# A change to a kernel

A Trainium2 kernel in raw Bass. Each change is traced through the code before it is run; then its result is given, and at the end why.

## The inputs

From the reference program:

~~~python
D_MODEL = 1024
BATCH = 1
SEQ = 512
DEPTH = 2
DEC_BATCH = 8
DEC_SEQ = 8
PAST_LEN = 512
PAGE_SIZE = 128
N_A_LAYERS = DEPTH // 2
N_B_LAYERS = DEPTH - N_A_LAYERS
HGRN_EXPAND = 128
HGRN_HEADS = D_MODEL // HGRN_EXPAND
HGRN_DK = HGRN_EXPAND
HGRN_DV = D_MODEL // HGRN_HEADS
HGRN_FD = HGRN_HEADS * HGRN_DK
HGRN_CHUNK = 64
FOX_HEAD_DIM = 64
FOX_HEADS = D_MODEL // FOX_HEAD_DIM
FOX_SCALE = FOX_HEAD_DIM ** -0.5
Q_BLOCK = 128
D_FF = ((8 * D_MODEL // 3 + 127) // 128) * 128
CONV_W = 3
EPS = 1e-6
kernel_name = "yoco_hgrn2_fox_convffn_step"
~~~

The reference program's inputs, by name, type and shape:

~~~text
x_prompt: float32 [1, 512, 1024]
x_sample: float32 [8, 8, 1024]
cache_k: float32 [40, 128, 16, 64]
cache_v: float32 [40, 128, 16, 64]
cache_logf: float32 [40, 128, 16]
state_hgrn: float32 [1, 8, 8, 128, 128]
state_conv: float32 [2, 8, 2, 2816]
page_table: int32 [8, 4]
norm_mix: float32 [2, 1024]
norm_ffn: float32 [2, 1024]
hgrn_w_in: float32 [1, 1024, 4096]
hgrn_lb_param: float32 [1, 1024]
hgrn_onorm: float32 [1, 128]
hgrn_w_o: float32 [1, 1024, 1024]
kv_norm: float32 [1024]
w_kvf: float32 [1024, 2064]
fox_b_f: float32 [16]
k_norm: float32 [64]
fox_w_qg: float32 [1, 1024, 2048]
q_norm: float32 [1, 64]
fox_w_o: float32 [1, 1024, 1024]
ffn_w_in: float32 [2, 1024, 5632]
ffn_conv_w: float32 [2, 3, 2816]
ffn_conv_b: float32 [2, 2816]
ffn_w_out: float32 [2, 2816, 1024]
~~~

## The kernel

This version passes the check below. Parts that the changes do not touch are left out, as marked.

~~~python
from contextlib import ExitStack
import concourse.bass as bass
from concourse import mybir
F32 = mybir.dt.float32
F32R = mybir.dt.float32r
BF16 = mybir.dt.bfloat16
U8 = mybir.dt.uint8
I32 = mybir.dt.int32
ALU = mybir.AluOpType
ACT = mybir.ActivationFunctionType
AX = mybir.AxisListType
P = 128
SEQ = 512
NSEQ = 8
DSEQ = 8
NS = NSEQ * DSEQ
T = SEQ + NS
HALF = T // 2
DT = 8
# ... lines 20 to 22 left out
CH = 128
NCH = SEQ // CH
PAGES = 4
EPS = 1e-6
LEVELS = [64, 32, 16, 8, 4, 2, 1]
SAMPLE_GRAM = {3: 0, 5: 5, 6: 6, 7: 7}
# ... lines 29 to 31 left out
B_MIX, B_WO0, B_FI0, B_FO0, B_KV, B_QG, B_WO1, B_FI1, B_FO1 = 0, 32, 40, 84, 108, 125, 141, 149, 193
# ... lines 33 to 52 left out
def build(nc, d):
    ctx = ExitStack()
    with ctx:
        def sb(name, shape, dt=F32):
            return ctx.enter_context(nc.sbuf_tensor(name, shape, dt))
        def sem(name):
            return ctx.enter_context(nc.semaphore(name))
# ... lines 60 to 86 left out
        mx = Region("mix")
        oh = mx("oh", [P, DT, T], F32R)
        ol = mx("ol", [P, DT, T], F32R)
        keep = mx("keep", [P, T])
        mean_head = mx("mean_head", [P, P])
        masks = mx("masks", [P, 8, P], U8, 1)
        blk = mx("blk", [P, 8])
        fr = mx("fr", [P, T]); fl = mx("fl", [P, T])
        qr = mx("qr", [P, T]); ql = mx("ql", [P, T])
        gr = mx("gr", [P, T]); gl = mx("gl", [P, T]); gate = mx("gate", [P, T])
        kd0 = fr
        b_ = mx("b", [P, 2, T]); k_ = mx("k", [P, 2, T]); q_ = mx("q", [P, 2, T])
        vT = mx("vT", [P, T])
# ... lines 100 to 107 stand in the diff
        osq = og
        ff = Region("ffn")
        gh = ff("gh", [P, FT, T], F32R)
        glo = ff("glo", [P, FT, T], F32R)
        UW = 2 + SEQ + NSEQ * (2 + DSEQ)
# ... lines 113 to 119 left out
        KT = kv("KT", [P, DT, T])
        Vt = kv("Vt", [P, NCH, 8 * P])
# ... lines 122 to 128 left out
        pg = kv("pg", [1, NSEQ * PAGES], I32)
        gate_log = kv("gate_log", [P, T])
        C = ssq
        t1 = Region("kvt", q_at)
        CL = t1("CL", [P, SEQ]); keep_c = t1("keep_c", [P, T])
# ... lines 134 to 140 left out
        Kd = t3("Kd", [P, DT, T])
        Vd = t3("Vd", [P, PAGES, 8 * P])
        neg_rep = t3("neg_rep", [P, P])
        bfc = t3("bfc", [P, 2 * P + NSEQ * NS], BF16, 2)
        assert t3.at <= x_at + 2 * DT * T * 4
        t4 = Region("att")
        QX = t4("QX", [P, 2, 2, SEQ])
        cX = t4("cX", [4, 2, SEQ], F32R)
        sel = t4("sel", [4, 2, P], F32R)
        Pr = t4("Pr", [P, 2, SEQ]); wide_at = t4.at; PT = t4("PT", [P, 2, NCH, P]); OT = t4("OT", [P, NCH, P])
        Qb = t4("Qb", [P, 8 * 144]); Pd = t4("Pd", [P, T]); PTd = t4("PTd", [P, PAGES + 1, P])
# ... lines 152 to 158 left out
        acc = ctx.enter_context(nc.psum_tensor("acc", [P, 2, 2, 512], F32))
        aux = ctx.enter_context(nc.psum_tensor("aux", [P, 4, 512], F32))
# ... lines 161 to 164 left out
        hi_done, lo_done, block_done, evac = sem("hi_done"), sem("lo_done"), sem("block_done"), sem("evac")
# ... lines 166 to 175 left out
        vT_ps, v_ok, vb_ok, kT_ps, kT_ok = [sem(n) for n in ("vT_ps", "v_ok", "vb_ok", "kT_ps", "kT_ok")]
# ... lines 177 to 184 left out
        ld_kv, pg_in, cl_in, fx_ok, fb_ok, fe_t, flf_ok, c16_ok, f_out, c_scan, rep_ps, c_ok, c_dram = [sem(n) for n in (
            "ld_kv", "pg_in", "cl_in", "fx_ok", "fb_ok", "fe_t", "flf_ok", "c16_ok", "f_out", "c_scan", "rep_ps", "c_ok", "c_dram")]
        gq_ok, kr_ok, ksq_ok, km_ps, kln_ok, krk_ok, kn_ok, v2_ok, v2_ps, vt_ok, z_set = [sem(n) for n in (
# ... lines 188 to 191 left out
        qx_ok, sc_ps, mx_ok, ex_ok, rc_ok, t_ps, pt_ok, pv_ps, ov_ok, u_ps, go_ok, ch_ok, cl_ok = [sem(n) for n in (
            "qx_ok", "sc_ps", "mx_ok", "ex_ok", "rc_ok", "t_ps", "pt_ok", "pv_ps", "ov_ok", "u_ps", "go_ok", "ch_ok", "cl_ok")]
        kd_in, vd_in, kn_in, qb_ok, cc_ok, d_ps, dmx_ok, dex_ok, drc_ok, dpn_ok, dt_ps, dpt_ok, dpv_ps, dgo_ok, zero_ok = [
            sem(n) for n in ("kd_in", "vd_in", "kn_in", "qb_ok", "cc_ok", "d_ps", "dmx_ok", "dex_ok", "drc_ok", "dpn_ok",
# ... lines 196 to 203 left out
        class Pos:
            def __init__(self, b0, i=0, step=0):
                assert step % RAW == 0
                self.b, self.slot, self.lap = b0 + step * i, b0 % RAW, b0 // RAW + (step // RAW) * i
        @block.sync
        def _(sp):
# ... lines 210 to 225 left out
            sp.dma_start(Z[:].rearrange("p a n -> p (a n)")[:, 0:8 * P], d["masks"]).then_inc(ld_mask, 16)
# ... lines 227 to 245 left out
            sp.wait_ge(block_done, B_KV)
# ... lines 247 to 256 left out
            for n in range(NSEQ):
                for j in range(PAGES):
                    sp.dma_start(CL[FOX * n:FOX * n + FOX, P * j:P * j + P], row_of(d["cache_f"], page(n, j)))\
                        .then_inc(cl_in, 16)
# ... lines 261 to 278 left out
            sp.wait_ge(block_done, B_QG)
# ... lines 280 to 285 left out
            sp.wait_ge(block_done, B_WO1)
# ... lines 287 to 293 left out
        def _(act):
            def hi(pos, width=1024):
                wait(act, block_done, pos.b - SPL + 1)
                act.wait_ge(w_in[pos.slot], 16 * pos.lap + 16)
                nc.scalar.activation(w_hi[:, pos.slot % SPL, 0:width], w_raw[:, pos.slot, 0:width], ACT.Copy)\
                    .then_inc(hi_done, 1)
# ... lines 300 to 306 left out
            def gain_hi(dst, m, g):
                nc.scalar.activation(tile_of(dst, m), tile_of(h, m), ACT.Copy, scale=col_of(gains, g + m)).then_inc(x_hi, 1)
            def stats(n):
                act.wait_ge(norm_ps, n + 1)
                nc.scalar.activation(halves(sq[:]), aux[:, 0:2, 0:HALF], ACT.Ln, bias=eps[:, 0:1]).then_inc(ln_done, 1)
# ... lines 312 to 326 left out
            def mixer(t, par, front, rec, tail):
                hd, td = t - 1, t - 2
                if front:
                    hi(Pos(1, t, 4))
# ... lines 331 to 339 left out
                if tail:
                    act.wait_ge(o_ps, td + 1)
                    nc.scalar.activation(osq[:, 0:SEQ], aux[:, 0, :], ACT.Square).then_inc(osq_ok, 1)
                    nc.scalar.activation(osq[:, SEQ:T], aux[:, 1, 0:NS], ACT.Square).then_inc(osq_ok, 1)
# ... lines 344 to 347 left out
                if tail:
                    act.wait_ge(on_ps, td + 1)
                    nc.scalar.activation(orr[:, 0:SEQ], aux[:, 3, :], ACT.Ln, bias=eps[:, 0:1]).then_inc(oln_ok, 1)
                    nc.scalar.activation(orr[:, SEQ:T], aux[:, 1, 64:64 + NS], ACT.Ln, bias=eps[:, 0:1]).then_inc(oln_ok, 1)
                    act.wait_ge(oln_ok, 2 * td + 2)
                    nc.scalar.activation(orr[:], orr[:], ACT.Exp, scale=-0.5).then_inc(orr_ok, 1)
                if front:
                    hi(Pos(2, t, 4))
                    softlog(fr, fl, fr_ok, f_t, t, b_ok, kd0_ok)
                if tail:
                    act.wait_ge(ogg_ok, td + 1)
                    nc.scalar.activation(tile_of(oh, td), og[:], ACT.Copy).then_inc(oh_ok, 1)
# ... lines 360 to 364 left out
                if rec:
                    act.wait_ge(vT_ps, hd + 1)
                    nc.scalar.activation(V[:], aux[:, 3, :].rearrange("p (c s) -> p c s", c=NCH), ACT.Copy).then_inc(v_ok, 1)
                    nc.scalar.activation(Vs[:], aux[0:NS, 2, 0:P], ACT.Copy).then_inc(v_ok, 1)
                if front:
                    hi(Pos(3, t, 4))
                if rec:
# ... lines 372 to 378 stand in the diff
                    rec_exp(hd, 4)
                if front:
                    hi(Pos(4, t, 4))
# ... lines 382 to 394 left out
            for m in range(DT):
                act.wait_ge(ld_h[m], 16)
                gain_hi(xh, m, G_MIX)
                if m == 0:
                    hi(Pos(0))
                square(m, m)
            hi(Pos(1))
            stats(0)
            def stage0():
                hi(Pos(2))
                softlog(fr, fl, fr_ok, f_t, 0)
                hi(Pos(3))
# ... lines 407 to 409 left out
                hi(Pos(4))
# ... lines 411 to 419 left out
            def ffn(layer, b_in, b_out, g_next, n_norm, h_base, s_base):
                n_h0 = h_base
                for m in range(DT):
                    hi(Pos(b_in - 8 + m + 1))
                    out_tile(m, n_h0 + m + 1, None, s_base + m, G_FFN + 8 * layer)
# ... lines 425 to 435 stand in the diff
                                     (a_[:, SEQ:T].rearrange("p (n t) -> p n t", n=NSEQ),
                                      u[:, 2 + SEQ:UW].rearrange("p (n t) -> p n t", n=NSEQ)[:, :, 2:])):
                        nc.scalar.activation(dst, src, ACT.Identity, scale=col_of(gains, cw + 2 * FT + f),
                                             bias=col_of(gains, G_CB + FT * layer + f)).then_inc(c0_ok, 1)
# ... lines 440 to 457 stand in the diff
                        act.wait_ge(h_ok, n_h0 + 8 + m + 1)
                        if g_next is not None:
                            if isinstance(i, int) and m == 0:
# ... lines 461 to 468 left out
            def key_norm(src, p, n):
# ... lines 470 to 472 left out
                nc.scalar.activation(halves(sq[:]), aux[:, 0:2, 0:HALF], ACT.Ln, bias=eps[:, 0:1]).then_inc(kln_ok, 1)
                wait(act, kn_ok, n)
                act.wait_ge(kln_ok, n + 1)
                nc.scalar.activation(sq[:], sq[:], ACT.Exp, scale=-0.5).then_inc(krk_ok, 1)
            def value_out(p, n):
                act.wait_ge(v2_ps, n + 1)
                nc.scalar.activation(Vt[:, :, bass.ds(P * p, P)], aux[:, 3, :].rearrange("p (c s) -> p c s", c=NCH), ACT.Copy)\
                    .then_inc(vt_ok, 1)
                nc.scalar.activation(Vst[0:NS, bass.ds(P * p, P)], aux[0:NS, 2, 0:P], ACT.Copy).then_inc(vt_ok, 1)
            hi(Pos(B_KV + 1))
# ... lines 483 to 489 left out
            def kv_pair(k, p, i, step, first):
                hi(Pos(B_KV + 2 + 2 * k, i, step))
                if not first:
                    value_out(p - 1, p - 1)
                gain_hi(x2h, p, G_MIX + DT)
                hi(Pos(B_KV + 3 + 2 * k, i, step))
                key_norm(KT, p, p)
# ... lines 497 to 523 left out
            def att(i, cur, prev):
                def ex(x):
# ... lines 526 to 528 left out
                    if not (isinstance(i, int) and n < 2):
                        act.wait_ge(t_ps, n - 1)
                    if not (isinstance(i, int) and n < 8):
# ... lines 532 to 534 left out
                def tcopy(x):
# ... lines 536 to 538 left out
                    if not (isinstance(i, int) and n < 2):
                        act.wait_ge(pv_ps, n - 1)
                    nc.scalar.activation(PT[:, x % 2, 0:tb + 1, :],
                                         T_ps[:, 0:P * (tb + 1)].rearrange("p (c s) -> p c s", c=tb + 1), ACT.Copy)\
                        .then_inc(pt_ok, 1)
                if prev:
                    act.wait_ge(dmx_ok, i)
                    if not (isinstance(i, int) and i < 2):
# ... lines 547 to 555 left out
                if prev:
                    act.wait_ge(dt_ps, i)
                    if not (isinstance(i, int) and i < 2):
                        act.wait_ge(dpv_ps, 2 * i - 2)
                    nc.scalar.activation(PTd[:, 0:PAGES, :], D_ps[:, 0, :].rearrange("p (c s) -> p c s", c=PAGES), ACT.Copy)\
                        .then_inc(dpt_ok, 1)
                    nc.scalar.activation(PTd[0:NS, PAGES, :], D_ps[0:NS, 1, 0:P], ACT.Copy).then_inc(dpt_ok, 1)
                if cur:
                    for x in range(2, 8):
                        tcopy(x - 2)
# ... lines 566 to 572 stand in the diff
                att(2 * i + 1, True, True)
            att(8, False, True)
            act.wait_ge(go_ok, 8)
            act.wait_ge(dgo_ok, 16)
            for p in range(DT):
                nc.scalar.activation(ah[:, p, :], GT[:, p, :], ACT.Copy).then_inc(ah_ok, 1)
            ffn(1, B_FI1, B_FO1, None, 3, 16, 24)
        @block.vector
        def _(dve):
            def lo(pos, width=1024):
                dve.wait_ge(hi_done, pos.b + 1)
                nc.vector.tensor_tensor(w_lo[:, pos.slot % SPL, 0:width], w_raw[:, pos.slot, 0:width],
                                        w_hi[:, pos.slot % SPL, 0:width].bitcast(F32), ALU.subtract).then_inc(lo_done, 1)
            def gain_lo(dst, src_hi, m, g, n):
                dve.wait_ge(x_hi, n + 1)
                nc.vector.scalar_tensor_tensor(out=tile_of(dst, m), in0=tile_of(h, m), scalar=col_of(gains, g + m),
                                               in1=tile_of(src_hi, m).bitcast(F32), op0=ALU.mult, op1=ALU.subtract)\
                    .then_inc(x_lo, 1)
            def scaled(dst, b, tp, done):
                dve.wait_ge(block_done, b + 1)
                nc.vector.tensor_tensor(halves(dst), acc[:, tp, :, 0:HALF], halves(rms[:]), ALU.mult).then_inc(done, 1)
# ... lines 594 to 597 left out
            def diff(hd, rp, j):
# ... lines 599 to 603 left out
                nc.vector.tensor_tensor(ev[:, :, 1, :], bv[:, :, 1, :], mid.to_broadcast([P, n, m]), ALU.subtract)
                nc.vector.tensor_tensor(ev[:, :, 0, :], mid.to_broadcast([P, n, m]), bv[:, :, 0, :], ALU.subtract)\
                    .then_inc(diff_ok, 1)
            def zed(hd, rp, j):
# ... lines 608 to 611 left out
                nc.vector.tensor_tensor(zv[:, :, 1, :], qv[:, :, 1, :], ev[:, :, 1, :], ALU.mult)
                nc.vector.tensor_tensor(zv[:, :, 0, :], kv[:, :, 0, :], ev[:, :, 0, :], ALU.mult).then_inc(z_ok, 1)
            def take(hd, g):
                wait(dve, gram_used, 8 * hd + g)
                dve.wait_ge(gram_ps, 8 * hd + g + 1)
# ... lines 617 to 623 stand in the diff
                hd, rp, td = t - 1, 1 - par, t - 2
                b0 = 4 * t
                def new_state(c):
                    dve.wait_ge(s1_ps, 2 * td + c + 1)
                    dve.wait_ge(s0_mul, td + 1)
                    s1 = S1[:, 4 * c:4 * c + 4]
                    nc.vector.tensor_tensor(s1, s1, aux[:, 2, :].rearrange("p (n v) -> p n v", n=4), ALU.add)\
                        .then_inc(s1_ok, 1)
                if front:
                    lo(Pos(1, t, 4))
                if rec:
# ... lines 635 to 638 left out
                    pb = b_[:, rp, 0:SEQ].rearrange("p (c s) -> p c s", c=NCH)
                    sbv = b_[:, rp, SEQ:T].rearrange("p (c s) -> p c s", c=NSEQ)
                    wait(dve, kT_ps, hd)
                    nc.vector.tensor_tensor(kd[:, 0:SEQ].rearrange("p (c s) -> p c s", c=NCH),
                                            pb[:, :, CH - 1:CH].to_broadcast([P, NCH, CH]), pb, ALU.subtract)
                    nc.vector.tensor_tensor(kd[:, SEQ:T].rearrange("p (c s) -> p c s", c=NSEQ),
                                            sbv[:, :, DSEQ - 1:DSEQ].to_broadcast([P, NSEQ, DSEQ]), sbv, ALU.subtract)\
# ... lines 646 to 650 left out
                    nc.vector.tensor_tensor(kd[:], kd[:], k_[:, rp], ALU.mult).then_inc(kd_ok, 1)
# ... lines 652 to 655 left out
                if rec:
                    dve.wait_ge(eb_ok, hd + 1)
                    wait(dve, o_ps, hd)
                    nc.vector.tensor_tensor(qd[:], q_[:, rp], eb[:], ALU.mult).then_inc(qd_ok, 1)
                    zed(hd, rp, 1)
                    diff(hd, rp, 2)
                if tail:
                    dve.wait_ge(orr_ok, td + 1)
                    g = gains[:, G_ON:G_ON + 1]
                    nc.vector.scalar_tensor_tensor(out=og[:, 0:SEQ], in0=aux[:, 0, :], scalar=g, in1=orr[:, 0:SEQ],
                                                   op0=ALU.mult, op1=ALU.mult).then_inc(og_ok, 1)
                    nc.vector.scalar_tensor_tensor(out=og[:, SEQ:T], in0=aux[:, 1, 0:NS], scalar=g, in1=orr[:, SEQ:T],
                                                   op0=ALU.mult, op1=ALU.mult).then_inc(og_ok, 1)
                    dve.wait_ge(og_ok, 2 * td + 2)
                    dve.wait_ge(gate_ok, td + 1)
                    nc.vector.tensor_tensor(og[:], og[:], gate[:], ALU.mult).then_inc(ogg_ok, 1)
# ... lines 672 to 684 left out
                if front:
                    logsig(fr, fl, f_t, lf_ok, t)
                    dve.wait_ge(lf_ok, t + 1)
                    nc.vector.tensor_tensor_scan(b_[:, par, :], keep[:], fl[:], 0.0, ALU.mult, ALU.add).then_inc(b_ok, 1)
# ... lines 689 to 699 left out
                if front:
                    lo(Pos(3, t, 4))
# ... lines 702 to 719 left out
                if front:
                    lo(Pos(4, t, 4))
                if rec:
# ... lines 723 to 727 left out
                    dv = aux[:, 3, :].rearrange("p (c v) -> p c v", c=NCH)
                    nc.vector.tensor_copy(S[:, 0], dv[:, 0]).then_inc(s_step, 1)
                    for c in range(1, NCH):
                        dve.wait_ge(s_step, 4 * hd + c)
                        nc.vector.scalar_tensor_tensor(out=S[:, c], in0=S[:, c - 1],
                                                       scalar=eb[:, CH * c + CH - 1:CH * c + CH],
                                                       in1=dv[:, c], op0=ALU.mult, op1=ALU.add).then_inc(s_step, 1)
                    take(hd, 7)
# ... lines 736 to 741 stand in the diff
                if m == 0:
                    lo(Pos(0))
            dve.wait_ge(rms_done, 1)
            dve.wait_ge(ld_const, 80)
            dve.wait_ge(ld_mask, 16)
            nc.vector.tensor_copy(masks[:].rearrange("p a n -> p (a n)"), Z[:].rearrange("p a n -> p (a n)")[:, 0:8 * P])\
# ... lines 748 to 756 left out
            def add_h(m, b, tp, n_h):
                dve.wait_ge(block_done, b + 1)
                nc.vector.tensor_tensor(halves(tile_of(h, m)), halves(tile_of(h, m)), acc[:, tp, :, 0:HALF], ALU.add)\
# ... lines 760 to 762 left out
            def ffn(layer, b_in, b_out, g_next, n_norm, h_base, x_base, t_in, t_out):
                for m in range(DT):
                    lo(Pos(b_in - 8 + m + 1))
                    add_h(m, b_in - 8 + m, (t_in - 8 + m) % 2, h_base + m + 1)
                    gain_lo(xl, xh, m, G_FFN + 8 * layer, x_base + m)
                lo(Pos(b_in + 1))
                dve.wait_ge(rms_done, n_norm + 1)
# ... lines 770 to 781 stand in the diff
                    wait(dve, c2_ok, 2 * n)
                    nc.vector.tensor_tensor(u[:, 2:2 + HALF], acc[:, tp, 0, 0:HALF], rms[:, 0:HALF], ALU.mult)
                    nc.vector.tensor_tensor(u[:, 2 + HALF:2 + SEQ], acc[:, tp, 1, 0:SEQ - HALF], rms[:, HALF:SEQ], ALU.mult)
                    us = u[:, 2 + SEQ:UW].rearrange("p (n t) -> p n t", n=NSEQ)
                    nc.vector.tensor_tensor(us[:, :, 2:], acc[:, tp, 1, SEQ - HALF:HALF].rearrange("p (n t) -> p n t", n=NSEQ),
                                            rms[:, SEQ:T].rearrange("p (n t) -> p n t", n=NSEQ), ALU.mult).then_inc(u_ok, 1)
                    dve.wait_ge(u_ok, n + 1)
                    nc.vector.sem_inc(evac, 1)
                    lo(Pos(b_in + 2 * k + 2, i, 4))
                    cw = G_CW + 3 * FT * layer
                    dve.wait_ge(c0_ok, 2 * n + 2)
                    dve.wait_ge(ubuf_ok, n + 1)
                    at = a_[:, SEQ:T].rearrange("p (n t) -> p n t", n=NSEQ)
                    for j in (1, 0):
                        w = col_of(gains, cw + FT * j + f)
                        nc.vector.scalar_tensor_tensor(out=a_[:, 0:SEQ], in0=u[:, j:j + SEQ], scalar=w, in1=a_[:, 0:SEQ],
                                                       op0=ALU.mult, op1=ALU.add)
                        nc.vector.scalar_tensor_tensor(out=at, in0=us[:, :, j:j + DSEQ], scalar=w, in1=at,
# ... lines 800 to 805 stand in the diff
                    dve.wait_ge(prod_ok, n + 1)
# ... lines 807 to 821 stand in the diff
                        add_h(m, b_out + 3 * m + 2, (t_out + m4) % 2, h_base + 8 + m + 1)
                        if g_next is not None:
                            gain_lo(xl, xh, m, g_next, x_base + 8 + m)
# ... lines 825 to 831 left out
            def key_gain(dst, p, n, g):
                dve.wait_ge(krk_ok, n + 1)
                nc.vector.scalar_tensor_tensor(out=tile_of(dst, p), in0=tile_of(dst, p), scalar=g, in1=sq[:],
                                               op0=ALU.mult, op1=ALU.mult).then_inc(kn_ok, 1)
            lo(Pos(B_KV + 1))
            dve.wait_ge(rms_done, 3)
            dve.wait_ge(block_done, B_KV + 1)
            dve.wait_ge(ld_kv, 64)
            nc.vector.tensor_scalar(gq[:], gains[:, G_Q:G_Q + 1], 0.125, None, ALU.mult).then_inc(gq_ok, 1)
            nc.vector.memset(Vst[:], 0.0).then_inc(z_set, 1)
            nc.vector.tensor_tensor(halves(fx[:]), acc[0:FOX, T_KV % 2, :, 0:HALF], halves(rms[0:FOX, :]), ALU.mult).then_inc(fx_ok, 1)
            dve.wait_ge(fx_ok, 1)
            nc.vector.sem_inc(evac, 1)
            nc.vector.tensor_scalar(fx[:], fx[:], gains[0:FOX, G_BF:G_BF + 1], None, ALU.add).then_inc(fb_ok, 1)
            lo(Pos(B_KV + 2))
# ... lines 847 to 849 left out
            dve.wait_ge(flf_ok, 1)
            nc.vector.tensor_tensor_scan(c16[:], keep_c[0:FOX, :], fx[:], 0.0, ALU.mult, ALU.add).then_inc(c16_ok, 1)
            dve.wait_ge(c16_ok, 1)
# ... lines 853 to 863 stand in the diff
                    lo(Pos(B_KV + 2 + 2 * k, i, step))
                key_raw(KT, p, p, b, (T_KV + 1) % 2)
                gain_lo(x2l, x2h, p, G_MIX + DT, 24 + p)
                lo(Pos(B_KV + 3 + 2 * k, i, step))
                if not (isinstance(p, int) and p < 2):
                    dve.wait_ge(v_out[k], 16 * (i if k == 0 else i))
                scaled(vT2[:, k, :], b + 1, T_KV % 2, v2_ok)
                dve.wait_ge(v2_ok, p + 1)
# ... lines 872 to 877 stand in the diff
                kv_pair(1, 2 * i + 1, i, 4, False)
            dve.wait_ge(gq_ok, 1)
            def qg_pair(k, p, i, step):
                b = B_QG + 2 * p
                lo(Pos(B_QG + 1 + 2 * k, i, step))
                if isinstance(p, int) and p == 0:
# ... lines 884 to 888 left out
                    dve.wait_ge(c_ok, 1)
                key_raw(QT, p, p + 8, b, T_QG % 2)
                lo(Pos(B_QG + 2 + 2 * k, i, step))
# ... lines 892 to 904 left out
            def att(i, cur, prev):
                def mx(x):
                    n = 8 * i + x
                    w = P * (x % 4 + 1)
                    dve.wait_ge(sc_ps, n + 1)
                    nc.vector.tensor_reduce(nm[:, x:x + 1], S_ps(x % 2)[:, 0:w], AX.X, ALU.max, negate=True).then_inc(mx_ok, 1)
                def over(x):
# ... lines 912 to 919 left out
                    nc.vector.tensor_scalar(OT[:, tb, 64 * a:64 * a + 64], O_ps[:, 64 * a:64 * a + 64],
                                            rr[:, x % 8:x % 8 + 1], None, ALU.mult).then_inc(ov_ok, 1)
                def diagonal(hf):
                    dve.wait_ge(dpv_ps, 2 * i - 1 + hf)
                    for a in range(2):
                        r, o = slice(64 * a, 64 * a + 64), 64 * hf + 8 * a
                        g = GT[r, 4 * hf:4 * hf + 4, bass.ds(SEQ + DSEQ * (i - 1), DSEQ)]
                        nc.vector.tensor_tensor(g[:, 0:3, :], O2_ps[r, 0:3 * 144].rearrange("p (k c) -> p k c", c=144)[:, :, o:o + 8],
                                                g[:, 0:3, :], ALU.mult)
                        last = nc.vector.tensor_tensor(g[:, 3, :], O2_ps[r, 3 * 144 + o:3 * 144 + o + 8], g[:, 3, :], ALU.mult)
                    last.then_inc(dgo_ok, 1)
# ... lines 931 to 933 left out
                if cur:
                    mx(0)
                if prev:
# ... lines 937 to 940 left out
                    nc.vector.tensor_scalar(Pd[:], Pd[:], dm[:, 2:3], None, ALU.mult).then_inc(dpn_ok, 1)
                if cur:
                    mx(1)
                if prev:
                    over(-1)
                if cur:
                    nc.vector.tensor_scalar(cc[:], C[:], col_of(seq_col, i), None, ALU.mult).then_inc(cc_ok, 1)
                    mx(2)
                if prev:
                    dve.wait_ge(u_ps, i)
                    g = tile_of(GT, i - 1)[:, 0:SEQ]
                    nc.vector.tensor_tensor(g, U_ps, g, ALU.mult).then_inc(go_ok, 1)
# ... lines 953 to 956 left out
                if cur:
                    mx(3)
                    over(1)
                    mx(4)
                    over(2)
                if prev:
                    diagonal(1)
                if cur:
                    for x in range(5, 8):
# ... lines 966 to 977 stand in the diff
            with dve.Fori(1, 4) as i:
                att(2 * i, True, True)
                att(2 * i + 1, True, True)
# ... lines 981 to 986 left out
        def _(pool):
            def add_square(n):
                pool.wait_ge(sq_done, n + 1)
                nc.gpsimd.tensor_tensor(ssq[:], ssq[:], sq[:], ALU.add).then_inc(ssq_done, 1)
# ... lines 991 to 998 left out
            def mixer(t, par, front, rec, tail):
# ... lines 1000 to 1005 left out
                if rec:
                    pool.wait_ge(g_sig, hd + 1)
                    wait(pool, ogg_ok, hd)
                    nc.gpsimd.tensor_tensor(gate[:], gr[:], gl[:], ALU.mult).then_inc(gate_ok, 1)
# ... lines 1010 to 1012 left out
                if tail:
                    pool.wait_ge(s_step, 4 * td + 4)
                    pool.dma_start(row_of(d["hgrn_p"], td), S[:, NCH - 1]).then_inc(s_out, 16)
# ... lines 1016 to 1018 left out
                if rec:
# ... lines 1020 to 1022 left out
                    e = eb[:, SEQ:T].rearrange("p (n t) -> p n t", n=NSEQ)[:, :, DSEQ - 1:DSEQ]
                    nc.gpsimd.tensor_tensor(S1[:], S0[:], e.to_broadcast([P, NSEQ, P]), ALU.mult).then_inc(s0_mul, 1)
                if front:
                    pool.wait_ge(q_sig, t + 1)
                    nc.gpsimd.tensor_tensor(q_[:, par], qr[:], ql[:], ALU.mult).then_inc(q_ok, 1)
# ... lines 1028 to 1034 stand in the diff
            mixer(0, 0, True, False, False)
            mixer(1, 1, True, True, False)
            with pool.Fori(1, 4) as i:
                mixer(2 * i, 0, True, True, True)
# ... lines 1039 to 1048 left out
            def ffn(layer, b_in, has_next, s_base):
# ... lines 1050 to 1056 left out
                def pair(f):
                    n = FT * layer + f
                    us = u[:, 2 + SEQ:UW].rearrange("p (n t) -> p n t", n=NSEQ)
                    ci = cin[:, bass.ds(16 * f, 16)].rearrange("p (n t) -> p n t", n=NSEQ)
                    wait(pool, c2_ok, 2 * n)
                    nc.gpsimd.tensor_copy(us[:, :, 0:2], ci).then_inc(ubuf_ok, 1)
                    pool.wait_ge(u_ok, n + 1)
                    nc.gpsimd.tensor_copy(cst[:, bass.ds(18 * f, 2)], u[:, SEQ:SEQ + 2]).then_inc(cst_ok, 1)
                    nc.gpsimd.tensor_copy(cst[:, bass.ds(18 * f + 2, 16)].rearrange("p (n t) -> p n t", n=NSEQ),
                                          us[:, :, DSEQ:DSEQ + 2]).then_inc(cst_ok, 1)
                    pool.wait_ge(sil_ok, n + 1)
                    nc.gpsimd.tensor_tensor(sil[:], sil[:], rms[:], ALU.mult).then_inc(silr_ok, 1)
                pair(0)
                with pool.Fori(1, FT) as f:
                    pair(f)
# ... lines 1072 to 1081 left out
            def kv_pair(k, p):
                pool.wait_ge(v2_ok, p + 1)
                pool.dma_start(row_of(d["v_out"], p), vT2[:, k, :]).then_inc(v_out[k], 16)
                pool.wait_ge(kn_ok, p + 1)
                pool.dma_start(row_of(d["k_out"], p), tile_of(KT, p)).then_inc(k_out[k], 16)
# ... lines 1087 to 1098 stand in the diff
                    nc.gpsimd.tensor_copy(QX[r, k, a, :], QT[r, bass.ds(i, 1), 0:SEQ].rearrange("p a n -> p (a n)"))\
                        .then_inc(qx_ok, 1)
            def sample_queries(i):
                wait(pool, d_ps, i)
                for a in range(2):
                    r = slice(64 * a, 64 * a + 64)
                    wait(pool, qx_ok, 2 * i + 2)
                    wait(pool, qb_ok, 2 * i + a)
# ... lines 1107 to 1121 stand in the diff
                for k in range(2):
                    queries(k, 2 * i + k)
                    sample_queries(2 * i + k)
            ffn(1, B_FI1, False, 24)
# ... lines 1126 to 1135 left out
        def _(pe):
            def gemm(pos, tile, tp, kts, rh, rl, first=True, last=True, wait_x=None, mid=None):
                pe.wait_ge(lo_done, pos.b + 1)
                if first:
                    wait(pe, evac, tile - 1)
                sp_ = pos.slot % SPL
                for j, kt in enumerate(kts):
                    if wait_x is not None:
                        pe.wait_ge(wait_x[0], wait_x[1] + kt + 1)
                    for n, (W, X) in enumerate(((w_hi, rl), (w_lo, rh), (w_hi, rh))):
                        for hf in range(2):
                            mm = nc.tensor.matmul(acc[:, tp, hf, 0:HALF], W[:, sp_, 128 * j:128 * j + 128],
                                                  X[:, kt, HALF * hf:HALF * hf + HALF],
                                                  start=(first and j == 0 and n == 0),
                                                  stop=(last and j == len(kts) - 1 and n == 2))
                    if mid is not None and j in mid:
                        mid[j]()
                mm.then_inc(block_done, 1)
            def norm(n, n_ssq):
                pe.wait_ge(ssq_done, n_ssq)
                for hf in range(2):
                    mm = nc.tensor.matmul(aux[:, hf, 0:HALF], mean_all[:], ssq[:, HALF * hf:HALF * hf + HALF],
                                          start=True, stop=True)
                mm.then_inc(norm_ps, 1)
            def gram(hd, rp, g):
                if g == 0:
                    pe.wait_ge(k_ok, hd + 1)
                    pe.wait_ge(q_ok, hd + 1)
                    lhs, rhs = k_[:, rp], q_[:, rp]
                else:
                    pe.wait_ge(z_ok, 7 * hd + g)
                    lhs = rhs = Z[:, (g - 1) % 2]
                wait(pe, gram_used, 8 * hd + g - 1)
                for c in range(NCH):
                    mm = nc.tensor.matmul(aux[:, g % 2, CH * c:CH * c + CH], lhs[:, CH * c:CH * c + CH],
                                          rhs[:, CH * c:CH * c + CH], start=True, stop=True)
                if g in SAMPLE_GRAM:
                    if g == 3:
                        pe.wait_ge(kT_ok, 2 * hd + 2)
# ... lines 1175 to 1181 stand in the diff
                    nc.tensor.transpose(aux[:, 3, CH * c:CH * c + CH], src[:, CH * c:CH * c + CH], ident[:])
                return nc.tensor.transpose(aux[0:NS, 2, 0:P], src[:, SEQ:T], ident[:])
            def mixer(t, par, front, rec, tail):
                hd, rp, td = t - 1, 1 - par, t - 2
# ... lines 1186 to 1197 left out
                def ds():
                    pe.wait_ge(kT_ok, 2 * hd + 2)
                    for c in range(NCH):
                        mm = nc.tensor.matmul(aux[:, 3, CH * c:CH * c + CH], kT[:, c], V[:, c], start=True, stop=True)
                    mm.then_inc(ds_ps, 1)
                def outs():
# ... lines 1204 to 1207 left out
                    for c in range(NCH):
                        o = aux[:, 0, CH * c:CH * c + CH]
                        nc.tensor.matmul(o, V[:, c], A[:, c], start=True, stop=(c == 0))
                        if c:
                            nc.tensor.matmul(o, S[:, c - 1], qd[:, CH * c:CH * c + CH], start=False, stop=True)
                    o = aux[:, 1, 0:NS]
                    for n in range(NSEQ):
                        nc.tensor.matmul(o[:, DSEQ * n:DSEQ * n + DSEQ], S0[:, n], qd[:, SEQ + DSEQ * n:SEQ + DSEQ * (n + 1)],
                                         start=(n == 0), stop=False)
                    nc.tensor.matmul(o, Vs[:], As[:], start=False, stop=True).then_inc(o_ps, 1)
                def state(c):
                    pe.wait_ge(vb_ok, td + 1)
                    wait(pe, s1_ok, 2 * td + c) if c else None
                    nc.tensor.matmul(aux[:, 2, :], kTs[:], Vb[:, 4 * c:4 * c + 4, :], start=True, stop=True).then_inc(s1_ps, 1)
                def onorm():
                    pe.wait_ge(s_step, 4 * td + 4)
                    pe.wait_ge(osq_ok, 2 * td + 2)
                    nc.tensor.matmul(aux[:, 3, :], mean_head[:], osq[:, 0:SEQ], start=True, stop=True)
                    nc.tensor.matmul(aux[:, 1, 64:64 + NS], mean_head[:], osq[:, SEQ:T], start=True, stop=True).then_inc(on_ps, 1)
# ... lines 1227 to 1257 left out
            def ffn(layer, b_in, b_out, t_in, t_out, x_base, n_norm, n_ssq, rh, rl, wait_first):
# ... lines 1259 to 1261 left out
                gemm(Pos(b_in), t_in, t_in % 2, range(DT), xh, xl, wait_x=(x_lo, x_base))
# ... lines 1263 to 1269 left out
                with pe.Fori(0, 2) as i:
                    for m in range(4):
                        for c, kts in enumerate(FO_K):
                            if m == 0:
                                pe.wait_ge(glo_ok, FT * layer + kts[-1] + 1)
                            gemm(Pos(b_out + 3 * m + c, i, 12), t_out + 4 * i + m, (t_out + m) % 2, kts, gh, glo,
                                 first=(c == 0), last=(c == 2))
# ... lines 1277 to 1279 left out
            def key_mean(n):
                pe.wait_ge(ksq_ok, n + 1)
                for hf in range(2):
                    mm = nc.tensor.matmul(aux[:, hf, 0:HALF], pair_mean[:], sq[:, HALF * hf:HALF * hf + HALF], start=True, stop=True)
                mm.then_inc(km_ps, 1)
# ... lines 1285 to 1288 left out
            def kv_pair(k, p, i, step):
                gemm(Pos(B_KV + 1 + 2 * k, i, step), T_KV + 1 + 2 * p, (T_KV + 1) % 2, range(DT), xh, xl)
                if isinstance(p, int) and p == 0:
# ... lines 1292 to 1294 left out
                    nc.tensor.matmul(aux[:, 2, 0:NS], rep16[:], c16[:, SEQ:T], start=True, stop=True).then_inc(rep_ps, 1)
                else:
                    if isinstance(p, int) and p == 1:
                        pe.wait_ge(c_ok, 1)
# ... lines 1299 to 1306 left out
            def qg_pair(k, p, i, step):
                first = isinstance(p, int) and p == 0
                gemm(Pos(B_QG + 2 * k, i, step), T_QG + 2 * p, T_QG % 2, range(DT), x2h, x2l, wait_x=(x_lo, 24) if first else None)
# ... lines 1310 to 1319 left out
            def att(k, i, cur, prev):
# ... lines 1321 to 1329 left out
                def turn_p(x):
# ... lines 1331 to 1333 left out
                    for j in range(tb + 1):
                        mm = nc.tensor.transpose(T_ps[:, P * j:P * j + P], Pr[:, x % 2, P * j:P * j + P], ident[:])
                    mm.then_inc(t_ps, 1)
                def pv(x):
# ... lines 1338 to 1340 left out
                    for j in range(tb + 1):
                        at = P * i if x >= 0 else P * (i - 1)
                        mm = nc.tensor.matmul(O_ps[:, 0:P], PT[:, x % 2, j, :], Vt[:, j, bass.ds(at, P)],
                                              start=(j == 0), stop=(j == tb))
                    mm.then_inc(pv_ps, 1)
                def sample_scores(piece):
# ... lines 1347 to 1355 left out
                    else:
# ... lines 1357 to 1360 left out
                        nc.tensor.matmul(D_ps[:, 1, HALF - NS:HALF], idb,
                                         bfc[:, bass.ds(2 * P + NS * i, NS)], start=False, stop=True).then_inc(d_ps, 1)
                def sample_out(p):
# ... lines 1364 to 1371 left out
                    mm = nc.tensor.matmul(o, Vst[:, P * p:P * p + P], PTd[:, PAGES, :], start=False, stop=True)
                    if p % 4 == 3:
                        mm.then_inc(dpv_ps, 1)
                if cur:
                    pe.wait_ge(qx_ok, 2 * i + 2)
                    pe.wait_ge(cx_in[k], 16 * (i // 2 + 1) if isinstance(i, int) else 8 * i + 16 - 8 * k)
# ... lines 1378 to 1383 left out
                if prev:
                    pe.wait_ge(dpn_ok, i)
                    for j in range(PAGES):
                        nc.tensor.transpose(D_ps[:, 0, P * j:P * j + P], Pd[:, P * j:P * j + P], ident[:])
                    nc.tensor.transpose(D_ps[0:NS, 1, 0:P], Pd[:, SEQ:T], ident[:]).then_inc(dt_ps, 1)
# ... lines 1389 to 1391 left out
                if prev:
# ... lines 1393 to 1395 left out
                    if not (isinstance(i, int) and i < 2):
                        pe.wait_ge(go_ok, i - 1)
                    for j in range(NCH):
                        mm = nc.tensor.transpose(U_ps[:, P * j:P * j + P], OT[:, j, :], ident[:])
                    mm.then_inc(u_ps, 1)
# ... lines 1401 to 1422 left out
                if cur:
                    for x in range(5, 8):
                        sample_scores(x - 4)
                        score(x)
# ... lines 1427 to 1435 stand in the diff
            att(1, 1, True, True)
            with pe.Fori(1, 4) as i:
                att(0, 2 * i, True, True)
# ... lines 1439 to 1441 left out
def consts():
# ... lines 1443 to 1452 left out
    c[0:NS, C_BLK:C_BLK + 8] = (i[:NS, None] // 8 == i[None, :8])
# ... lines 1454 to 1462 left out
def kernel(**inputs):
# ... lines 1464 to 1473 left out
    x = np.concatenate([v["x_prompt"].reshape(SEQ, -1), v["x_sample"].reshape(NS, -1)]).T.reshape(DT, P, T)
# ... lines 1475 to 1487 left out
    cc, masks = consts()
# ... lines 1489 to 1544 left out
~~~

## The check

Each version is built for the chip and then run in the instruction-level simulator with its race detector on. The run must end, and the outputs must be finite and agree with the reference within bounds. A version can fail by a data race, a semaphore race, a deadlock, NaN or inf, wrong values, a read of memory that it has not written, or a refusal by the build. The simulator fills memory that was never written with NaN and refuses most reads of bytes that still belong to an earlier tile.

## Change 1, to the kernel above

~~~diff
--- before.py
+++ after.py
@@ -100,8 +100,8 @@
         eb = mx("eb", [P, T]); qd = mx("qd", [P, T]); kd = mx("kd", [P, T])
         E = mx("E", [P, 2, T]); Z = mx("Z", [P, 2, T])
         A = mx("A", [P, NCH, P]); As = mx("As", [NS, NS])
-        V = mx("V", [P, NCH, P]); Vs = mx("Vs", [NS, P]); Vb = mx("Vb", [NS, NSEQ, P])
-        kT = mx("kT", [P, NCH, P]); kTs = mx("kTs", [NS, P])
+        V = mx("V", [P, NCH, P]); Vs = mx("Vs", [NS, P]); Vb = mx("Vb", [P, NSEQ, P])
+        kT = mx("kT", [P, NCH, P]); kTs = mx("kTs", [P, P])
         S = mx("S", [P, NCH, P])
         S0 = mx("S0", [P, NSEQ, P]); S1 = mx("S1", [P, NSEQ, P])
         orr = mx("orr", [P, T]); og = mx("og", [P, T])
@@ -372,7 +372,7 @@
                     rec_exp(hd, 3)
                     act.wait_ge(kT_ps, hd + 1)
                     nc.scalar.activation(kT[:], aux[:, 3, :].rearrange("p (c s) -> p c s", c=NCH), ACT.Copy).then_inc(kT_ok, 1)
-                    nc.scalar.activation(kTs[:], aux[0:NS, 2, 0:P], ACT.Copy).then_inc(kT_ok, 1)
+                    nc.scalar.activation(kTs[0:NS, :], aux[0:NS, 2, 0:P], ACT.Copy).then_inc(kT_ok, 1)
                 if front:
                     softlog(qr, ql, qr_ok, q_t, t, q_ok)
                 if rec:
@@ -425,11 +425,9 @@
                 hi(Pos(b_in + 1))
                 stats(n_norm)
                 nc.scalar.preload_act_table_set("silu_and_others")
-                def pair(k, i, first):
+                def pair(k, i):
                     f = 2 * i + k
                     n = FT * layer + f
-                    if not first:
-                        hi(Pos(b_in + 2 * k + 1, i, 4))
                     act.wait_ge(u_ok, n + 1)
                     cw = G_CW + 3 * FT * layer
                     for dst, src in ((a_[:, 0:SEQ], u[:, 2:2 + SEQ]),
@@ -440,18 +438,19 @@
                     hi(Pos(b_in + 2 * k + 2, i, 4))
                     act.wait_ge(c2_ok, 2 * n + 2)
                     nc.scalar.activation(sil[:], a_[:], ACT.Silu).then_inc(sil_ok, 1)
+                    hi(Pos(b_in + 2 * k + 3, i, 4))
                     act.wait_ge(prod_ok, n + 1)
                     nc.scalar.activation(tile_of(gh, f), sil[:], ACT.Copy).then_inc(gh_ok, 1)
-                pair(0, 0, True)
-                pair(1, 0, False)
+                pair(0, 0)
+                pair(1, 0)
                 with act.Fori(1, FT // 2) as i:
-                    pair(0, i, False)
-                    pair(1, i, False)
+                    pair(0, i)
+                    pair(1, i)
                 nc.scalar.preload_act_table_set("natural_log_exp_and_others")
                 def body(i, last):
                     for m4 in range(4):
                         for c in range(3):
-                            if not (last and m4 == 3 and c == 2):
+                            if not (last and m4 == 3 and c == 2) and not (isinstance(i, int) and i == m4 == c == 0):
                                 nxt = (c + 1) % 3
                                 hi(Pos(b_out + 3 * m4 + c + 1, i, 12), 128 * len(FO_K[nxt]) if not (m4 == 3 and c == 2) else 1024)
                         m = 4 * i + m4
@@ -566,7 +565,7 @@
                         ex(x)
                     tcopy(6)
             att(0, True, False)
-            act.wait_ge(zero_ok, 6)
+            act.wait_ge(zero_ok, 5)
             att(1, True, True)
             with act.Fori(1, 4) as i:
                 att(2 * i, True, True)
@@ -617,7 +616,7 @@
                 nc.vector.sem_inc(taking, 1)
                 mk = masks[:, g:g + 1, :]
                 if g in SAMPLE_GRAM:
-                    nc.vector.copy_predicated(As[:], masks[0:NS, SAMPLE_GRAM[g], 0:NS], aux[0:NS, 2, 0:NS])
+                    nc.vector.copy_predicated(As[:], masks[0:NS, SAMPLE_GRAM[g], 0:NS], aux[0:NS, 2, P - NS:P])
                 nc.vector.copy_predicated(A[:], mk.to_broadcast([P, NCH, P]),
                                           aux[:, g % 2, :].rearrange("p (c s) -> p c s", c=NCH)).then_inc(gram_used, 1)
             def mixer(t, par, front, rec, tail):
@@ -736,6 +735,8 @@
             nc.vector.memset(eps[:], EPS).then_inc(setup, 1)
             nc.vector.memset(A[:], 0.0)
             nc.vector.memset(As[:], 0.0)
+            nc.vector.memset(kTs[NS:P, :], 0.0)
+            nc.vector.memset(Vb[NS:P], 0.0)
             dve.wait_ge(ld_gain, 16)
             for m in range(DT):
                 gain_lo(xl, xh, m, G_MIX, m)
@@ -770,12 +771,10 @@
                 dve.wait_ge(s_out, 16 * HEADS)
                 dve.wait_ge(s1_out, 16 * HEADS)
                 nc.vector.memset(u[:, 0:2], 0.0)
-                def pair(k, i, first):
+                def pair(k, i):
                     f = 2 * i + k
                     n = FT * layer + f
                     b = b_in + 2 * f
-                    if not first:
-                        lo(Pos(b_in + 2 * k + 1, i, 4))
                     tp = (t_in) % 2
                     dve.wait_ge(block_done, b + 1)
                     wait(dve, cst_ok, 2 * n)
@@ -800,6 +799,7 @@
                                                        op0=ALU.mult, op1=ALU.add).then_inc(c2_ok, 1)
                         if j == 1:
                             dve.wait_ge(c2_ok, 2 * n + 1)
+                    lo(Pos(b_in + 2 * k + 3, i, 4))
                     dve.wait_ge(silr_ok, n + 1)
                     dve.wait_ge(block_done, b + 2)
                     nc.vector.tensor_tensor(halves(sil[:]), acc[:, 1 - tp, :, 0:HALF], halves(sil[:]), ALU.mult).then_inc(prod_ok, 1)
@@ -807,15 +807,15 @@
                     nc.vector.sem_inc(evac, 1)
                     dve.wait_ge(gh_ok, n + 1)
                     nc.vector.tensor_tensor(tile_of(glo, f), sil[:], tile_of(gh, f).bitcast(F32), ALU.subtract).then_inc(glo_ok, 1)
-                pair(0, 0, True)
-                pair(1, 0, False)
+                pair(0, 0)
+                pair(1, 0)
                 with dve.Fori(1, FT // 2) as i:
-                    pair(0, i, False)
-                    pair(1, i, False)
+                    pair(0, i)
+                    pair(1, i)
                 def body(i, last):
                     for m4 in range(4):
                         for c in range(3):
-                            if not (last and m4 == 3 and c == 2):
+                            if not (last and m4 == 3 and c == 2) and not (isinstance(i, int) and i == m4 == c == 0):
                                 nxt = (c + 1) % 3
                                 lo(Pos(b_out + 3 * m4 + c + 1, i, 12), 128 * len(FO_K[nxt]) if not (m4 == 3 and c == 2) else 1024)
                         m = 4 * i + m4
@@ -853,11 +853,6 @@
             nc.vector.tensor_copy(c16h[:], c16[:]).then_inc(ch_ok, 1)
             dve.wait_ge(ch_ok, 1)
             nc.vector.tensor_tensor(c16l[:], c16[:], c16h[:].bitcast(F32), ALU.subtract).then_inc(cl_ok, 1)
-            dve.wait_ge(cl_in, 16 * NSEQ * PAGES)
-            nc.vector.tensor_tensor_scan(C[:, 0:SEQ], keep_c[:, 0:SEQ], CL[:], 0.0, ALU.mult, ALU.add).then_inc(c_scan, 1)
-            dve.wait_ge(c_scan, 1)
-            dve.wait_ge(rep_ps, 1)
-            nc.vector.tensor_scalar(C[:, SEQ:T], aux[:, 2, 0:NS], C[:, SEQ - 1:SEQ], None, ALU.add).then_inc(c_ok, 1)
             def kv_pair(k, p, i, step, first):
                 b = B_KV + 1 + 2 * p
                 if not first:
@@ -872,6 +867,11 @@
                 nc.vector.sem_inc(evac, 1)
                 key_gain(KT, p, p, gains[:, G_K:G_K + 1])
             kv_pair(0, 0, 0, 4, True)
+            dve.wait_ge(cl_in, 16 * NSEQ * PAGES)
+            nc.vector.tensor_tensor_scan(C[:, 0:SEQ], keep_c[:, 0:SEQ], CL[:], 0.0, ALU.mult, ALU.add).then_inc(c_scan, 1)
+            dve.wait_ge(c_scan, 1)
+            dve.wait_ge(rep_ps, 1)
+            nc.vector.tensor_scalar(C[:, SEQ:T], aux[:, 2, 0:NS], C[:, SEQ - 1:SEQ], None, ALU.add).then_inc(c_ok, 1)
             kv_pair(1, 1, 0, 4, False)
             with dve.Fori(1, 4) as i:
                 kv_pair(0, 2 * i, i, 4, False)
@@ -966,12 +966,10 @@
                         mx(x)
                         over(x - 2)
             dve.wait_ge(block_done, B_WO1)
-            nc.vector.memset(QX[64:P, 0, 0, :], 0.0)
-            nc.vector.memset(QX[0:64, 0, 1, :], 0.0).then_inc(zero_ok, 1)
-            nc.vector.memset(Qb[:], 0.0).then_inc(zero_ok, 1)
             dve.wait_ge(ld_mask, 48)
             nc.vector.tensor_copy(bfc[:], wide[:, 0:2 * P + NSEQ * NS]).then_inc(zero_ok, 1)
             nc.vector.tensor_copy(sel[:].rearrange("p a n -> p (a n)"), wide[0:4, 2 * P + NSEQ * NS:]).then_inc(zero_ok, 1)
+            nc.vector.memset(Qb[:], 0.0).then_inc(zero_ok, 1)
             dve.wait_ge(gt_ok, 8)
             att(0, True, False)
             att(1, True, True)
@@ -1028,7 +1026,7 @@
                 if rec:
                     pool.wait_ge(v_ok, 2 * hd + 2)
                     wait(pool, s1_ps, 2 * hd)
-                    nc.gpsimd.tensor_tensor(Vb[:], Vs[:].unsqueeze(1).to_broadcast([NS, NSEQ, P]),
+                    nc.gpsimd.tensor_tensor(Vb[0:NS], Vs[:].unsqueeze(1).to_broadcast([NS, NSEQ, P]),
                                             blk[0:NS, :].unsqueeze(2).to_broadcast([NS, NSEQ, P]), ALU.mult).then_inc(vb_ok, 1)
             pool.dma_start(S0[:].rearrange("p n v -> p (n v)"), d["s0"][0]).then_inc(s0_in, 16)
             pool.wait_ge(ld_const, 80)
@@ -1087,12 +1085,18 @@
             with pool.Fori(0, 4) as i:
                 kv_pair(0, 2 * i)
                 kv_pair(1, 2 * i + 1)
+            pool.wait_ge(block_done, B_QG)
+            nc.gpsimd.tensor_copy(Kd[:, :, SEQ:T], KT[:, :, SEQ:T]).then_inc(kn_in, 1)
             pool.wait_ge(block_done, B_WO1)
             pool.wait_ge(c_dram, 32)
-            pool.wait_ge(zero_ok, 4)
+            pool.wait_ge(kn_in, 1)
+            nc.gpsimd.memset(QX[:, 0], 0.0).then_inc(kn_in, 1)
             def queries(k, i):
                 wait(pool, sc_ps, 8 * (i - 1))
                 pool.dma_start(cX[:, k, :], d["c_row"][bass.ds(2 * i, 2)].rearrange("h e n -> (h e) n")).then_inc(cx_in[k], 16)
+                if isinstance(i, int) and i == 0:
+                    pool.wait_ge(kn_ok, 9)
+                    pool.wait_ge(kn_in, 2)
                 for a in range(2):
                     r = slice(64 * a, 64 * a + 64)
                     wait(pool, qx_ok, 2 * i + a)
@@ -1107,15 +1111,13 @@
                     nc.gpsimd.tensor_copy(Qb[r, :].rearrange("p (k c) -> p k c", c=144)[:, :, 8 * a:8 * a + 8],
                                           QT[r, :, bass.ds(SEQ + DSEQ * i, DSEQ)]).then_inc(qb_ok, 1)
             queries(0, 0)
-            pool.wait_ge(qx_ok, 2)
-            nc.gpsimd.tensor_copy(Kd[:, :, SEQ:T], KT[:, :, SEQ:T]).then_inc(kn_in, 1)
-            pool.wait_ge(kn_in, 1)
+            pool.wait_ge(zero_ok, 3)
             sample_queries(0)
             pool.wait_ge(qb_ok, 2)
             nc.gpsimd.memset(QX[:, 1], 0.0).then_inc(zero_ok, 1)
+            pool.wait_ge(zero_ok, 4)
+            nc.gpsimd.memset(PTd[:], 0.0).then_inc(zero_ok, 1)
             pool.wait_ge(zero_ok, 5)
-            nc.gpsimd.memset(PTd[:], 0.0).then_inc(zero_ok, 1)
-            pool.wait_ge(zero_ok, 6)
             queries(1, 1)
             sample_queries(1)
             with pool.Fori(1, 4) as i:
@@ -1175,7 +1177,7 @@
                         lhs, rhs = k_[:, rp], q_[:, rp]
                     elif g > 5:
                         pe.wait_ge(gram_used, 8 * hd + g)
-                    mm = nc.tensor.matmul(aux[0:NS, 2, 0:NS], lhs[:, SEQ:T], rhs[:, SEQ:T], start=True, stop=True)
+                    mm = nc.tensor.matmul(aux[0:NS, 2, 0:P], lhs[:, SEQ:T], rhs[:, T - P:T], start=True, stop=True)
                 mm.then_inc(gram_ps, 1)
             def turn(src):
                 for c in range(NCH):
@@ -1427,9 +1429,9 @@
                         turn_p(x - 1)
                         pv(x - 2)
                     sample_scores(4)
-            pe.wait_ge(zero_ok, 4)
+            pe.wait_ge(zero_ok, 3)
             pe.wait_ge(ld_mask, 48)
-            pe.wait_ge(kn_in, 1)
+            pe.wait_ge(kn_in, 2)
             pe.wait_ge(vt_ok, 16)
             pe.wait_ge(gt_ok, 8)
             att(0, 0, True, False)
~~~

### Trace

1. Hunks in order.
   - `Vb`, `kTs` grow to P partitions. ACT writes `kTs[0:NS]`, Pool writes `Vb[0:NS]`, and DVE zeroes rows NS:P at the start.
   - FFN `pair` on ACT and DVE: the split of block `b_in+2k+1` at the start is replaced by `b_in+2k+3` after Silu (ACT) or after the taps (DVE). `body` skips its first split.
   - `take` reads `aux[0:NS, 2, P-NS:P]`. The sample gram matmul writes `aux[0:NS, 2, 0:P]` from `rhs[:, T-P:T]`.
   - DVE: the C scan moves behind `kv_pair(0, 0)`.
   - `zero_ok` is renumbered. The zeroing of `QX[:, 0]` moves to Pool under `kn_in`. The `Kd` copy moves ahead to `block_done >= B_QG`.

2. Widened state operands. `state(c)` multiplies `kTs[:]` by `Vb[:, 4c:4c+4, :]`, now with K=128. Are rows 64..127 written first? `memset(kTs[NS:P, :])` and `memset(Vb[NS:P])` sit at setup, before DVE's first `gain_lo`. PE reaches `state` only after many waits on later DVE increments (`x_lo`, `z_ok`, `gram_used`), and the Trainium skill states strict FIFO for the VectorE queue. The later writers touch rows 0:64 only, so the extra products are zero. Start partition 64 with 64 rows fits a quadrant. A 64-row tile already reserved its bytes on all partitions, so space does not grow.

3. Sample gram. T-P = 448, so rhs columns 448..575 give 128 output columns. The wanted 512..575 land at 64..127 = `P-NS:P`, which `take` reads. Are columns 448..511 of rhs written? For g=3 rhs is `q_[:, rp]`, which Pool writes whole. For g=5,6,7 it is `Z`, whose columns 0:SEQ the prompt gram of the same g reads behind the same `z_ok`.

4. Bank 2 reuse. Gram 3 waits `kT_ok >= 2hd+2`, so the transposed sample block in 0:P has been read. Gram 5 waits `gram_used >= 8hd+4`, which take 3 raised. Gram 6 waits 8hd+6 (take 5) and gram 7 waits 8hd+7 (take 6). The bank-wide state output already overlapped the old 0:NS, so the wider write meets no new neighbour.

5. FFN block numbering. Let b = b_in+2f. Pair f now splits b+2 and then b+3.
   - f=0: b_in+1 is split before the pair, then +2 and +3.
   - f=1: +4, +5.
   - i=5, k=0: f=10, +22, +23.
   - Last, f=21: +44 and +45. With 40 and 84, +44 = b_out and +45 = b_out+1; with 149 and 193 likewise.
   
   `body` at i=m4=c=0 would have split b_out+1 and is skipped for an integer i. Its calls are left out. `last` is a Python flag, and the skip is applied alike on both engines. The next split, at c=1, is b_out+2, so the count continues.

6. Does the earlier split deadlock? `hi(b+3)` waits `block_done >= b+3-SPL+1`. SPL is left out; at 2 this is b+2, meaning gemm b+1 is finished. That gemm needs `lo_done >= b+2`, raised by the previous pair's last `lo`. Its tile needs the accumulator of tile b-1 evacuated, which the previous pair did after its product. Neither comes from this pair's product. ACT reaches `hi(b+3)` after `c2_ok` 2n+2, which DVE raises before its own `lo(b+3)`. For f=21 the condition is that the final up gemm is finished, with the same sources. No cycle forms.

7. Width of block b_out+1. It used `128 * len(FO_K[1])` and now uses 1024. Could the tail be unwritten? The slot held full 1024-wide blocks on earlier laps, so if this load is narrower, a tail would keep that data. PE reads only `len(kts)` sub-blocks of it. The write to `w_hi` is behind the same `block_done` wait, and the raw read behind `w_in`. Such a tail would be finite and unused.

8. C scan. DVE now finishes `kv_pair(0, 0)` first. PE at p==0 writes `aux[:, 2, 0:NS]` with `rep_ps`; the transposes into bank 2 wait for `c_ok` at p==1. `key_mean(0)` writes banks 0 and 1. Does `kv_pair(0, 0)` need `c_ok`? Its waits are `lo`, `block_done`, `x_hi` in `gain_lo`, DVE's own `kr_ok` and `v2_ok`, and `krk_ok` through `km_ps`. ACT's pair 0 skips `value_out`. PE's wait on `c_ok` belongs to p==1. DVE then raises `c_ok` before `kv_pair(1, 1)`, and `lo(B_KV+3)`, which PE's p==1 gemm needs, has been issued in pair 0. CL now lives across the writes of `vT2`; their placement is in left-out lines.

9. `Kd` copy. Kd 18432 + Vd 16384 + neg_rep 512 + bfc 1536 = 36864 = 2*8*576*4, so if the assert is met exactly t3 starts at `x_at` and Kd covers xh. Is xh still read? KV gemms use xh, xl; QG gemms use x2h, x2l. `block_done >= B_QG` ends the KV gemms. KT is complete because Pool's loop waited `kn_ok` up to 8. Columns SEQ:T are the samples.

10. `kn_in` and `zero_ok`. Pool raises `kn_in` to 1 (copy), waits 1, and raises 2 (QX memset). PE waits 2. `queries(0, 0)` waits `kn_in` 2 before copying into QX, which also covers the warning that consecutive Pool instructions do not fence the cores. `zero_ok`: DVE raises bfc 1, sel 2, Qb 3. Pool waits 3, raises 4, waits 4, raises 5 with PTd. PE waits 3 and ACT waits 5. Pool's increments follow its wait at 3, so no other engine's increment can satisfy PE's threshold early.

11. The removed `pool.wait_ge(zero_ok, 4)` also ordered Pool behind DVE's QG tail. What did it cover? `queries(0, 0)` reads QT tile 0: the new `kn_ok >= 9` gives it. `sample_queries(0)` reads all QT tiles and writes Qb: `zero_ok >= 3`, behind DVE's whole QG work, gives both. `queries(1, 1)` follows that. The QX memset is behind `block_done >= B_WO1` only; it needs that no QG tail temporary shares its bytes. `gate_log` is in the kv region and `sq` is used by `key_norm` in both the KV and the QG phase; the att base is left out, and no printed tail operand is shown there.

12. DVE's order bfc, sel, Qb: `wide` starts at PT, with 1024 floats = 4096 bytes, exactly PT's size, so zeroing Qb later does not meet it.

13. The printed lines close every suspicion. The riskiest new access is Pool's memset of `QX[:, 0]` during DVE's QG tail, ordered by `pool.wait_ge(block_done, B_WO1)`. A hidden overlap there would appear as a data race. The forecast is a pass.

Verdict before the run: it passes the check (chance of passing: 75 in 100).

### Result

The version passed the check.

## Why change 1 passed

A near version failed with a semaphore race:

~~~text
SemaphoreRace: DVE (I-4424) increments semaphore 252:zero_ok from 1 to 2 and is not ordered after Pool (I-5585)'s wait for it >= 1, which can be met by Pool (I-5581) (incremented it to 1) and also by this update: on hardware the wait may pass after either.
~~~

From that version to this one:

~~~diff
--- before.py
+++ after.py
@@ -566,5 +566,5 @@
                     tcopy(6)
             att(0, True, False)
-            act.wait_ge(zero_ok, 6)
+            act.wait_ge(zero_ok, 5)
             att(1, True, True)
             with act.Fori(1, 4) as i:
@@ -1091,5 +1091,5 @@
             pool.wait_ge(c_dram, 32)
             pool.wait_ge(kn_in, 1)
-            nc.gpsimd.memset(QX[:, 0], 0.0).then_inc(zero_ok, 1)
+            nc.gpsimd.memset(QX[:, 0], 0.0).then_inc(kn_in, 1)
             def queries(k, i):
                 wait(pool, sc_ps, 8 * (i - 1))
@@ -1097,5 +1097,5 @@
                 if isinstance(i, int) and i == 0:
                     pool.wait_ge(kn_ok, 9)
-                    pool.wait_ge(zero_ok, 1)
+                    pool.wait_ge(kn_in, 2)
                 for a in range(2):
                     r = slice(64 * a, 64 * a + 64)
@@ -1112,11 +1112,11 @@
                                           QT[r, :, bass.ds(SEQ + DSEQ * i, DSEQ)]).then_inc(qb_ok, 1)
             queries(0, 0)
-            pool.wait_ge(zero_ok, 4)
+            pool.wait_ge(zero_ok, 3)
             sample_queries(0)
             pool.wait_ge(qb_ok, 2)
             nc.gpsimd.memset(QX[:, 1], 0.0).then_inc(zero_ok, 1)
+            pool.wait_ge(zero_ok, 4)
+            nc.gpsimd.memset(PTd[:], 0.0).then_inc(zero_ok, 1)
             pool.wait_ge(zero_ok, 5)
-            nc.gpsimd.memset(PTd[:], 0.0).then_inc(zero_ok, 1)
-            pool.wait_ge(zero_ok, 6)
             queries(1, 1)
             sample_queries(1)
@@ -1430,7 +1430,7 @@
                         pv(x - 2)
                     sample_scores(4)
-            pe.wait_ge(zero_ok, 4)
+            pe.wait_ge(zero_ok, 3)
             pe.wait_ge(ld_mask, 48)
-            pe.wait_ge(kn_in, 1)
+            pe.wait_ge(kn_in, 2)
             pe.wait_ge(vt_ok, 16)
             pe.wait_ge(gt_ok, 8)
~~~

The fragile place is Pool's own fence after zeroing `QX[:, 0]`. `queries(0, 0)` copies 64-partition halves into that buffer, and the Trainium skill's GPSIMD page says consecutive Pool instructions do not order the Q7 cores. The wait must therefore prove that this memset finished.

In the near version the memset raised `zero_ok` and Pool waited `zero_ok >= 1`. DVE raises `zero_ok` too, after the `bfc`, `sel` and `Qb` writes, with nothing ordering it against Pool there. The message names this: Pool (I-5581) brought it to 1, DVE (I-4424) went from 1 to 2 unordered, and either could meet the wait. The DVE write is likely `bfc`, the first of its three. On a chip the wait could then pass with the memset unfinished (not run).

Here the memset ends in `.then_inc(kn_in, 1)` and Pool waits `kn_in >= 2`. Both printed increments are Pool's, the second behind `pool.wait_ge(kn_in, 1)`. PE waits for 2 as well.

`zero_ok` then takes 1, 2, 3 from DVE. Pool adds 4 and 5 only after `pool.wait_ge(zero_ok, 3)`, so each threshold has one meaning. The deciding rule comes from the message: a wait must not be satisfiable by an unordered increment that stands for something else.

The trace in hindsight. The forecast was right. Step 10 decided it: it recounts `kn_in` as 1, 2 and `zero_ok` as 1 to 5, and finds the fence against the Q7 warning. Its reason for PE's threshold of 3 also holds.

Step 2 is false in "fits a quadrant": 64 rows from partition 64 cover two 32-partition quadrants. Step 11 is false in "behind `block_done >= B_WO1` only": `c_dram >= 32` and `kn_in >= 1` stand before that memset too.

Step 13 is false in "The printed lines close every suspicion". Steps 6, 7, 8, 9, 11 and 12 rest partly on left-out lines: the value of `SPL`, the loaded weight widths, the `CL` and `vT2` placement, the start of t3, the att base and the declaration of `wide`. The pass settles for the simulator that none of them causes a reported fault; the chip is not run. Step 13 ranks the memset against DVE's tail as riskiest, while the near failure lay in the memset's completion fence.

To carry over. When a buffer's zeroing moves to another engine, check that the semaphore its completion raises has no unordered increment from elsewhere at the awaited value. Then recount every remaining threshold of both semaphores.
